# A change to a kernel

A Trainium2 kernel in Tile. Each change is traced through the code before it is run; then its result is given, and at the end why.

## The inputs

From the reference program:

~~~python
D_MODEL = 2048
BATCH = 1
SEQ = 256
DEPTH = 1
DILATED_GROUPS = ((128, 1), (512, 4), (2048, 16))
N_ATTN_GROUPS = len(DILATED_GROUPS)
HEADS_PER_GROUP = 4
HEAD_DIM = 128
N_ATTN_HEADS = N_ATTN_GROUPS * HEADS_PER_GROUP
QKV_W = N_ATTN_HEADS * HEAD_DIM
ATTN_OUT = HEADS_PER_GROUP * HEAD_DIM
REL_BUCKETS = 32
REL_MAX_DIST = 2048
D_INNER = 2 * D_MODEL
SSM_HEAD_DIM = 64
SSM_HEADS = D_INNER // SSM_HEAD_DIM
SSM_GROUPS = 8
HEADS_PER_SSM_GROUP = SSM_HEADS // SSM_GROUPS
D_STATE = 128
CONV_K = 4
CHUNK = 128
CONV_DIM = D_INNER + 2 * SSM_GROUPS * D_STATE
D_FF = ((8 * D_MODEL // 3 + 255) // 256) * 256
SPLITS = (QKV_W, QKV_W, QKV_W, D_INNER, CONV_DIM, SSM_HEADS, D_MODEL, D_MODEL)
N_IN = sum(SPLITS)
EPS = 1e-6
BRANCH_WIDTH = D_MODEL // 2
N_BRANCH = 3
PLE_DIM = 256
NORM_EPS = 1e-6
LRU_BLOCK = 64
LRU_BLOCKS = BRANCH_WIDTH // LRU_BLOCK
CONV_WIDTH = 4
LRU_C = 8.0
NSA_HEADS = BRANCH_WIDTH // HEAD_DIM
NSA_KV_HEADS = 2
CMP_BLOCK = 32
CMP_STRIDE = 16
def setup_inputs(seed=0):
    out = dict(first_inputs(seed))
    for name, value in second_inputs(seed + 1).items():
        if name != "x":
            out[name + "_2"] = value
    return out
def setup_inputs(seed=0):
    import zlib
    import numpy as np
    out = dict(_drawn_inputs(seed))
    spreads = {}
    factors = {'b_mod': 3.621,
     'conv_b': 8.0,
     'd_skip': 4.404,
     'ssm_norm_w': 3.161,
     'conv_b_2': 2.744,
     'lru_ba_2': 52.161,
     'lru_bx_2': 22.084,
     'cmp_pos_2': 8.0,
     'nsa_q_gain_2': 8.0,
     'nsa_k_gain_2': 8.0,
     'fox_q_gain_2': 8.0,
     'fox_k_gain_2': 8.0}
    for name, (base, spread) in spreads.items():
        noise = np.random.default_rng([zlib.crc32(name.encode()), seed]).standard_normal(out[name].shape)
        drawn = base * np.exp(spread * noise) if base else spread * noise
        out[name] = jnp.asarray(drawn.astype(out[name].dtype))
    for name, factor in factors.items():
        out[name] = (out[name] * factor).astype(out[name].dtype)
    return out
~~~

## The kernel

This version passes the check below. Parts that the changes do not touch are left out, as marked.

~~~python
import math
from collections import deque
import numpy as np
import concourse.bacc as bacc
import concourse.bass as bass
import concourse.tile as tile
from concourse import mybir
from concourse.bass_utils import run_bass_kernel_spmd
F32 = mybir.dt.float32
F32R = mybir.dt.float32r
ACT = mybir.ActivationFunctionType
ALU = mybir.AluOpType
AX = mybir.AxisListType
D = 2048
S = 256
NEG = -1.0e30
EPS = 1e-6
BLOCKS2 = [("lx", 0), ("lg", 0), ("lx", 1), ("lg", 1), ("cmp", 0), ("kk", 0), ("vv", 0),
           ("nq", 0), ("ng", 0), ("nq", 1), ("ng", 1)] \
    + [(n, h) for h in range(2) for n in ("fq", "fk", "fv", "fgt")]
CMP_AT = {("vv", 0): 0, ("nq", 0): 1}
B2 = {k: i for i, k in enumerate(BLOCKS2)}
FFN_PARTS = ((0, 4), (4, 8), (8, 11))
RAW_BUFS, HL_BUFS, SPLIT_AHEAD = 4, 5, 3
START_GROUPS = ((2, 4), (4, 6), (6, 8))
H_STEPS = 10
NSA_W, FOX_W, ATT_W = 2, 4, 2
GATE_LAG, DT_LAG, BIAS_LAG = 12, 6, 4
SSM_PACE, SSM_BG, MERGE_BG, FFN_BG, BLK2_BG = 3, 3, 2, 2, 2
FIRST_AHEAD = 3
FIRST_STEPS = (2, 2, 1, 1, 1, 2, 1, 1, 1, 1, 2, 2, 2, 1, 1, 1, 1, 1)
class WeightStream:
    def __init__(self, nc, raw_pool, hl_pool):
        self.nc, self.raw_pool, self.hl_pool = nc, raw_pool, hl_pool
        self.units, self.raw, self.hl = [], {}, {}
        self.n_dma = self.n_split = self.u = 0
    def add(self, name, ap):
        self.units.append((name, ap))
    def _dma(self, upto):
        while self.n_dma <= upto and self.n_dma < len(self.units):
            ap = self.units[self.n_dma][1]
            t = self.raw_pool.tile([128, 1024], F32, name="wraw")
            v = t.rearrange("p (k n) -> p k n", n=ap.shape[2])
            self.nc.sync.dma_start(v, ap)
            self.raw[self.n_dma] = t
            self.n_dma += 1
    def _split(self):
        i = self.n_split
        self._dma(i)
        raw = self.raw.pop(i)
        hi = self.hl_pool.tile([128, 1024], F32R, name="whi")
        lo = self.hl_pool.tile([128, 1024], F32R, name="wlo")
        self.nc.scalar.activation(hi, raw, ACT.Copy)
        self.nc.vector.tensor_tensor(lo, raw, hi.bitcast(F32), op=ALU.subtract)
        n = self.units[i][1].shape[2]
        self.hl[i] = tuple(t.rearrange("p (k n) -> p k n", n=n) for t in (hi, lo))
        self._dma(i + RAW_BUFS)
        self.n_split += 1
    def next(self, name):
        assert self.units[self.u][0] == name, (self.units[self.u][0], name)
        while self.n_split <= self.u + SPLIT_AHEAD and self.n_split < len(self.units):
            self._split()
        return self._take()
    def ahead(self, n):
        self._dma(n - 1)
    def _take(self):
        r = self.hl.pop(self.u)
        self.u += 1
        return r
def build(tc, a, dbg=None):
    nc = tc.nc
    dbg = dbg or {}
    def dump(name, ap):
        if name in dbg:
            nc.gpsimd.dma_start(dbg[name], ap)
    from contextlib import ExitStack
    with ExitStack() as es:
        def pool(name, bufs, **kw):
            return es.enter_context(tc.tile_pool(name=name, bufs=bufs, **kw))
        cp = pool("const", 1)
        rawp = pool("raw", RAW_BUFS)
        hlp = pool("hl", HL_BUFS)
        s8p = pool("s8", 10)
        s4p = pool("s4", 11)
        s2p = pool("s2", 6)
        smp = pool("sm", 14)
        pmp = pool("pm", 4, space=bass.MemoryType.PSUM)
        pqp = pool("pq", 4, space=bass.MemoryType.PSUM)
        drp = pool("dr", 1, space=bass.MemoryType.DRAM)
        def s8(shape, dtype=F32):
            return s8p.tile(shape, dtype, name="s8", padded_shape=None)
        def s4(shape, dtype=F32):
            return s4p.tile(shape, dtype, name="s4")
        def s2(shape, dtype=F32):
            return s2p.tile(shape, dtype, name="s2")
        def sm(shape, dtype=F32):
            return smp.tile(shape, dtype, name="sm")
        def pm():
            return pmp.tile([128, 512], F32, name="pm")
        def pq():
            return pqp.tile([128, 512], F32, name="pq")
        def mm(o, l, r, start=True, stop=True):
            nc.tensor.matmul(o, l, r, start=start, stop=stop, skip_group_check=True)
        act = nc.scalar.activation
        last_dve = [None]
        def tt(o, x, y, op):
            last_dve[0] = nc.vector.tensor_tensor(o, x, y, op=op).ins
        def ts(o, x, s1, op0, s2_=None, op1=None):
            if op1 is None:
                nc.vector.tensor_scalar(o, x, s1, None, op0=op0)
            else:
                nc.vector.tensor_scalar(o, x, s1, s2_, op0=op0, op1=op1)
        def stt(o, x, s1, y, op0, op1):
            nc.vector.scalar_tensor_tensor(o, x, s1, y, op0=op0, op1=op1)
        def bc(ap, n):
            return ap.unsqueeze(2).broadcast_to([ap.shape[0], ap.shape[1], n])
        def rows(dram_ap, offset, n):
            return bass.AP(tensor=dram_ap.tensor, offset=dram_ap.offset + offset, ap=[[0, 128], [1, n]])
        gates = []
        def gate(ap):
            t = cp.tile([128, 1], F32, name=f"gate{len(gates)}")
            gates.append(nc.gpsimd.tensor_copy(t, ap).ins)
        def gdma(o, i):
            if gates:
                with tc.issue_after(gates[-1]):
                    nc.gpsimd.dma_start(o, i)
            else:
                nc.gpsimd.dma_start(o, i)
        def const(name, shape, dma=None):
            t = cp.tile(shape, F32, name="c_" + name)
            (dma or gdma)(t, a[name])
            return t
        ccol = const("c_col", [128, 16], nc.scalar.dma_start)
        bmod_col = const("bmod_col", [128, 6, 16], nc.scalar.dma_start)
        n1w = const("n1w", [128, 16], nc.scalar.dma_start)
        xres = [s8([128, D]) for _ in range(2)]
        for t in range(2):
            nc.scalar.dma_start(xres[t], a["x"][t * 128:(t + 1) * 128, :])
        ident = const("ident", [128, 128], nc.scalar.dma_start)
        ones_w = cp.tile([128, 256], F32, name="ones")
        nc.vector.memset(ones_w, 1.0)
        ones = ones_w[:, 0:128]
        epst = cp.tile([128, 1], F32, name="epst")
        nc.vector.memset(epst, EPS)
        csil = cp.tile([128, 16], F32, name="csil")
        act(csil, ccol, ACT.Silu)
        bsc1 = cp.tile([128, 2, 16], F32, name="bsc1")
        ts(bsc1[:, 0, :], bmod_col[:, 1, :], 1.0, ALU.add)
        ts(bsc1[:, 1, :], bmod_col[:, 4, :], 1.0, ALU.add)
        ws = WeightStream(nc, rawp, hlp)
        def plan(name, ap, idx=()):
            for i in idx:
                ap = ap[i]
            if len(ap.shape) == 3:
                ws.add(name, ap)
            else:
                for kc in range(ap.shape[0]):
                    ws.add(name, ap[kc])
        for k0, k1 in START_GROUPS:
            for b in range(9):
                for kp in range(k0, k1):
                    plan("qkv", a["win"], (b, kp))
        plan("dt", a["win_dt"])
        for hb in range(2):
# ... lines 165 to 174 left out
        for nb in range(4):
            plan("ga", a["win"], (29 + 2 * nb,))
            plan("ap", a["wap"], (nb,))
            if nb == 0:
                for n2 in range(4):
# ... lines 180 to 212 left out
        def advance(q):
            while q:
                try:
                    next(q[0])
                    return
                except StopIteration:
                    q.popleft()
        def step():
            pace["n"] += 1
            if pace["n"] % pace["background"] == 0:
                advance(background)
            for _ in range(pace["jobs"]):
                advance(jobs)
        def finish(q=jobs):
            while q:
                advance(q)
        def together(*gens):
            gens = deque(gens)
            while gens:
                try:
                    next(gens[0])
                    gens.rotate(-1)
                except StopIteration:
                    gens.popleft()
                    continue
                yield
        def mm3(ps, lh, ll, rh, rl, start, stop):
            mm(ps, lh, rh, start, False)
            mm(ps, lh, rl, False, False)
            mm(ps, ll, rh, False, stop)
        def unit_a(ps, hl, opnd, k0, start, stop, n=512):
            for t in range(2):
                c = slice(t * 128, t * 128 + 128)
                for j in range(2):
                    xh, xl = opnd(k0 + j)
                    mm3(ps[t][:, 0:n], xh[:, c], xl[:, c], hl[0][:, j, :], hl[1][:, j, :],
                        start and j == 0, stop and j == 1)
        def unit_b(ps, hl, opnd, k0, start, stop):
            for j in range(2):
                xh, xl = opnd(k0 + j)
                for m in range(4):
                    c = slice(m * 128, m * 128 + 128)
                    p = ps[m // 2][:, (m % 2) * 256:(m % 2) * 256 + 256]
                    mm3(p, hl[0][:, j, c], hl[1][:, j, c], xh, xl,
                        start and j == 0 and m % 2 == 0, stop and j == 1)
        def unit_narrow(ps, hl, opnd, k0, start, stop):
            for j in range(8):
                xh, xl = opnd(k0 + j)
                mm3(ps[:, 0:256], hl[0][:, j, :], hl[1][:, j, :], xh, xl, start and j == 0, stop and j == 7)
        def chunk(kind, name, opnd, nk, ps=None, k_first=0, first=True, last=True, beside=None):
            ps = ps or [pm(), pm()]
            f = unit_a if kind == "A" else unit_b
            for k in range(0, nk, 2):
                hl = ws.next(name)
                f(ps, hl, opnd, k_first + k, first and k == 0, last and k + 2 >= nk)
                if beside:
                    beside(k // 2)
                step()
            return ps
        def mtile(ps, m):
            return ps[m // 2][:, (m % 2) * 256:(m % 2) * 256 + 256]
        def hilo(hi, lo, src):
            act(hi, src, ACT.Copy)
            tt(lo, src, hi.bitcast(F32), ALU.subtract)
        def rstd_of(ss, n, width, scale=1.0):
            r = sm([128, 32])[:, 0:n]
            act(r, ss, ACT.Sqrt, bias=epst, scale=1.0 / width)
            nc.vector.reciprocal(r, r)
            if scale != 1.0:
                ts(r, r, scale, ALU.mult)
            return r
        def table(func, after):
            act(sm([128, 1]), after, func)
        def scaled(u, x, nb, r):
            n = 256 if nb == 0 else 512
            for c in range(0, 512, n):
                for t in range(2):
                    ts(u[:, t, c:c + n], x[t][:, nb * 512 + c:nb * 512 + c + n], r[:, t:t + 1], ALU.mult)
        class Operand:
            def __init__(self, nk, slots="s8"):
                self.t = {}
                self.slots = slots
            def alloc(self, q):
                if q not in self.t:
                    if self.slots == "s8":
                        t = s8([128, 2, 4, 256], F32R)
                        self.t[q] = (t[:, 0], t[:, 1])
                    else:
                        self.t[q] = (s4([128, 4, 256], F32R), s4([128, 4, 256], F32R))
            def hi(self, k, n=1):
                self.alloc(k // 4)
                h = self.t[k // 4][0]
                return h[:, k % 4, :] if n == 1 else h[:, k % 4:k % 4 + n, :]
            def lo(self, k, n=1):
                self.alloc(k // 4)
                l_ = self.t[k // 4][1]
                return l_[:, k % 4, :] if n == 1 else l_[:, k % 4:k % 4 + n, :]
            def __call__(self, k):
                return self.hi(k), self.lo(k)
        def to_operand(src, op, k0, nk, gain=None, shift=None, keep=None, both=False):
            for k in range(0, nk, 2):
                ps = pq()
                for j in range(2):
                    for t in range(2):
                        nc.tensor.transpose(ps[:, j * 256 + t * 128:j * 256 + t * 128 + 128],
                                            src(t)[:, (k + j) * 128:(k + j + 1) * 128], ident)
                pv = ps.rearrange("p (j t) -> p j t", j=2)
                if gain is None:
                    hilo(op.hi(k0 + k, 2), op.lo(k0 + k, 2), pv)
                else:
                    hf = s2([128, 2, 256])
                    for j in range(2):
                        kk = k0 + k + j
                        if shift is None and both and j:
                            ts(hf[:, j], pv[:, j], gain[:, kk:kk + 1], ALU.mult)
                        elif shift is None:
                            act(hf[:, j], pv[:, j], ACT.Copy, scale=gain[:, kk:kk + 1])
                        elif j == 0 or not both:
                            act(hf[:, j], pv[:, j], ACT.Identity, scale=gain[:, kk:kk + 1], bias=shift[:, kk:kk + 1])
                        else:
                            ts(hf[:, j], pv[:, j], gain[:, kk:kk + 1], ALU.mult, shift[:, kk:kk + 1], ALU.add)
                    if keep is not None:
                        keep.append(hf)
                    hilo(op.hi(k0 + k, 2), op.lo(k0 + k, 2), hf)
                yield
        ss = sm([128, 32])
        for t in range(2):
            junk = s8([128, D])
            act(junk, xres[t], ACT.Square, accum_out=ss[:, t:t + 1])
        r1 = rstd_of(ss[:, 0:2], 2, D)
        for t in range(2):
            ts(xres[t], xres[t], r1[:, t:t + 1], ALU.mult)
        gain1 = cp.tile([128, 16], F32, name="gain1")
        shift1 = cp.tile([128, 16], F32, name="shift1")
        hT = Operand(16)
        qk = [s8([128, 2, 4, 256]) for _ in range(3)]
        vtok = [s4([128, 2, 512]) for _ in range(3)]
        def mod_acc(acc, raw, k0, nk):
            for k in range(nk):
                if k0 + k == 0:
                    ts(acc, raw[:, k, :], csil[:, 0:1], ALU.mult)
                else:
                    stt(acc, raw[:, k, :], csil[:, k0 + k:k0 + k + 1], acc, ALU.mult, ALU.add)
        made = [0]
        def job_h(kp, keep=None):
            acc = s2([128, 512])
            for kc in range(8):
                raw = s4([128, 2, 512])
                nc.sync.dma_start(raw, a["wmod_s"][kp, kc])
                mod_acc(acc, raw, 2 * kc, 2)
                yield
            pc = pq()
            for j in range(4):
                mm(pc[:, j:j + 1], acc[:, j * 128:(j + 1) * 128], ones[:, 0:1])
            ks = slice(2 * kp, 2 * kp + 2)
            tt(gain1[:, ks], pc[:, 0:2], bsc1[:, 0, ks], ALU.add)
            tt(gain1[:, ks], gain1[:, ks], n1w[:, ks], ALU.mult)
            tt(shift1[:, ks], pc[:, 2:4], bmod_col[:, 0, ks], ALU.add)
            yield from to_operand(lambda t: xres[t][:, kp * 256:(kp + 1) * 256], hT, kp * 2, 2, gain1, shift1, keep, both=kp < 1)
            made[0] = kp + 1
        def qkv_dst(b, i):
            if b < 6:
                return qk[b % 3][:, b // 3, 2 * i:2 * i + 2, :].rearrange("p m t -> p (m t)")
            return vtok[b - 6][:, i, :]
        n_first = 9 * START_GROUPS[0][0]
        first = [None] * n_first
        def load_first(i):
            if i < n_first:
                first[i] = hlp.tile([128, 2, 512], F32, name=("whi", "wlo")[i % 2])
                nc.sync.dma_start(first[i], a["win"][i % 9][i // 9])
        keep = []
        with tc.high_priority():
# ... lines 385 to 391 left out
        for i in range(n_first):
# ... lines 393 to 401 left out
            for j in range(2):
                x, w = keep[kp][:, j], first[i][:, j]
                for m in range(4):
                    if b < 6:
                        mm(ps[m // 2][:, (m % 2) * 256:(m % 2) * 256 + 256], w[:, m * 128:(m + 1) * 128], x,
                           j == 0 and m % 2 == 0, j == 1)
                    elif m < 2:
                        mm(ps[m], x[:, m * 128:(m + 1) * 128], w, j == 0 and (b < 8 or kp == 0), j == 1 and b < 8)
            for h in range(2):
                if b == 8:
                    pass
                elif kp == 0:
                    act(qkv_dst(b, h), ps[h], ACT.Copy)
                else:
                    tt(qkv_dst(b, h), ps[h], qkv_dst(b, h), ALU.add)
        n = 0
        for i, (k0, k1) in enumerate(START_GROUPS):
            while made[0] < k1:
                advance(background)
            if k0 == 2:
                gate(hT.hi(3)[:, 0:1].bitcast(F32))
            more = (START_GROUPS[i + 1][1] - made[0]) * H_STEPS if i + 1 < len(START_GROUPS) else 0
            units, n = 9 * (k1 - k0), 0
            for b in range(9):
                ps = whole if b == 8 else [pm(), pm()]
                for kp in range(k0, k1):
                    (unit_b if b < 6 else unit_a)(ps, ws.next("qkv"), hT, 2 * kp, kp == k0 and b < 8,
                                                  kp == 7 if b == 8 else kp == k1 - 1)
                    n += 1
                    for _ in range(more * n // units - more * (n - 1) // units):
                        advance(background)
                for i_ in range(2):
                    if b < 8:
                        tt(qkv_dst(b, i_), ps[i_], qkv_dst(b, i_), ALU.add)
                    elif k1 == 8:
                        act(qkv_dst(b, i_), ps[i_], ACT.Copy)
        dump("hT", hT.t[0][0].bitcast(F32))
        tri = const("tri", [128, 128])
        flip = const("flip", [128, 128])
        convw = const("convw", [128, 48, 5])
        n2w = const("n2w", [128, 16])
        snw = const("snw", [128, 32])
        def small(name, shape):
            return cp.tile(shape, F32, name=name)
        pdt = pq()
        for k in (0, 8):
            unit_narrow(pdt, ws.next("dt"), hT, k, k == 0, k == 8)
        dt = small("dt", [128, 2, 64])
        acum = small("acum", [128, 2, 64])
        expa = small("expa", [128, 64])
        decay = small("decay", [128, 64])
        dsk = small("dsk", [128, 64])
        gdma(dsk, rows(a["d_skip"], 0, 64))
        aT_d = drp.tile([64, 256], F32, name="aT_d")
        def softplus_parts(z, e):
            act(e, z, ACT.Abs)
            act(e, e, ACT.Exp, scale=-1.0)
            act(e, e, ACT.Ln, bias=1.0)
        def job_dt():
            dtb = sm([64, 2])
            gdma(dtb, a["dtab"])
            z = s2([64, 256])
            ts(z, pdt[0:64, 0:256], dtb[:, 0:1], ALU.add)
            e = s2([64, 256])
            softplus_parts(z, e)
            ea = sm([64, 1])
            act(ea, dtb[:, 1:2], ACT.Exp)
            yield
            stt(z, z, 0.0, e, ALU.max, ALU.add)
            ts(e, z, ea, ALU.mult, -1.0, ALU.mult)
            aT = s2([64, 256])
            for c in range(2):
                cs = slice(c * 128, c * 128 + 128)
                nc.vector.tensor_tensor_scan(aT[:, cs], ones_w[0:64, 0:128], e[:, cs], 0.0, op0=ALU.mult, op1=ALU.add)
            gdma(aT_d, aT)
            act(e[:, 0:128], aT[:, 0:128], ACT.Exp, scale=-1.0, bias=aT[:, 127:128])
            act(e[:, 128:256], aT[:, 128:256], ACT.Exp)
            for _ in range(DT_LAG):
                yield
            pt = pq()
            for i, src in enumerate((z, aT, e)):
                for c in range(2):
                    nc.tensor.transpose(pt[:, (2 * i + c) * 64:(2 * i + c + 1) * 64], src[:, c * 128:(c + 1) * 128],
                                        ident[0:64, 0:64])
            pv = pt.rearrange("p (i h) -> p i h", h=64)
            nc.vector.tensor_copy(dt, pv[:, 0:2])
            nc.vector.tensor_copy(acum, pv[:, 2:4])
            nc.vector.tensor_copy(decay, pv[:, 4])
            nc.vector.tensor_copy(expa, pv[:, 5])
            yield
        biasT = []
        vec_d = drp.tile([3, 4, 384], F32, name="vec_d")
        hankel = {}
        def job_hankel(g):
            relb = sm([32, 4])
            gdma(relb, a["rel_bias"][:, g * 4:(g + 1) * 4])
            oh = s2([32, 384])
            gdma(oh, a["onehot"][g])
            bm = s2([4, 384])
            gdma(bm, a["bmask"][g])
            pv = pq()
            mm(pv[0:4, 0:384], relb, oh)
            vec = s2([4, 384])
            tt(vec, pv[0:4, 0:384], bm, ALU.add)
            gdma(vec_d[g], vec)
            hankel[g] = s4([128, 4, 256])
            vd = vec_d[g]
            gdma(hankel[g], bass.AP(tensor=vd.tensor, offset=vd.offset, ap=[[1, 128], [384, 4], [1, 256]]))
            yield
        def job_bias(g, lag):
            for _ in range(lag):
                yield
            bt = s4([128, 4, 256])
            for h in range(0, 4, 2):
                pv = pq()
                mm(pv, flip, hankel[g][:, h:h + 2, :].rearrange("p h j -> p (h j)"))
                act(bt[:, h:h + 2, :], pv.rearrange("p (h j) -> p h j", h=2), ACT.Copy)
                yield
            del hankel[g]
            biasT.append(bt)
        for j in (job_dt(), job_hankel(0), job_hankel(1), job_bias(0, BIAS_LAG), job_hankel(2), job_bias(1, BIAS_LAG), job_bias(2, BIAS_LAG)):
            jobs.append(j)
        gain2 = cp.tile([128, 16], F32, name="gain2")
        shift2 = cp.tile([128, 16], F32, name="shift2")
        def job_mod_cols(which):
            for b in range(4):
                blk = (0 if which == "sc" else 4) + b
                acc = s2([128, 512])
                for kc in range(8):
                    raw = s4([128, 2, 512])
                    nc.sync.dma_start(raw, a["wmod_r"][blk, kc])
                    mod_acc(acc, raw, 2 * kc, 2)
                    yield
                pc = pq()
                for j in range(4):
                    mm(pc[:, j:j + 1], acc[:, j * 128:(j + 1) * 128], ones[:, 0:1])
                ks = slice(b * 4, b * 4 + 4)
                if which == "sc":
                    tt(gain2[:, ks], pc[:, 0:4], bsc1[:, 1, ks], ALU.add)
                    tt(gain2[:, ks], gain2[:, ks], n2w[:, ks], ALU.mult)
                else:
                    tt(shift2[:, ks], pc[:, 0:4], bmod_col[:, 3, ks], ALU.add)
                yield
        rows_made = {"g1": 0, "g2": 0}
        def need_row(which, b):
            while rows_made[which] <= b:
                advance(background)
        def job_mod_row(which, out, slot):
            base, off = (8, 2 * D) if which == "g1" else (12, 5 * D)
            for b in range(4):
                acc = s2([128, 512])
                for kc in range(8):
                    raw = slot([128, 2, 512])
                    nc.sync.dma_start(raw, a["wmod_r"][base + b, kc])
                    mod_acc(acc, raw, 2 * kc, 2)
                    yield
                bb = s2([128, 512])
                gdma(bb, rows(a["b_mod"], off + b * 512, 512))
                pc = pq()
                mm(pc, ones, acc)
                tt(out[:, b * 512:(b + 1) * 512], pc, bb, ALU.add)
                rows_made[which] = b + 1
                yield
        background.append(job_mod_cols("sc"))
        background.append(job_mod_cols("sh"))
        attnT = Operand(4)
        att_scale = 1.0 / math.sqrt(128.0)
        def job_attn(h):
            pT = [s4([128, 3, 128]), s4([128, 6, 128])]
            for t in range(2):
                ns = 128 * (t + 1)
                L = s4([128, 3, 256])[:, :, 0:ns]
                for g in range(3):
                    ps = pq()
                    mm(ps[:, 0:ns], qk[g][:, 0, h, t * 128:(t + 1) * 128], qk[g][:, 1, h, 0:ns])
                    stt(L[:, g, :], ps[:, 0:ns], att_scale, biasT[g][:, h, 256 - ns:256], ALU.mult, ALU.add)
                    yield
                m = sm([128, 1])
                nc.vector.tensor_reduce(m, L, axis=AX.XY, op=ALU.max, negate=True)
                s_ = sm([128, 1])
                act(L, L, ACT.Exp, bias=m, accum_out=s_)
                nc.vector.reciprocal(s_, s_)
                ts(L, L, s_, ALU.mult)
                yield
                nblk = 3 * (t + 1)
                for b0 in range(0, nblk, 3):
                    ps = pq()
                    for b in range(b0, b0 + 3):
                        g, sb = b // (t + 1), b % (t + 1)
                        nc.tensor.transpose(ps[:, (b - b0) * 128:(b - b0 + 1) * 128],
                                            L[:, g, sb * 128:(sb + 1) * 128], ident)
                    act(pT[t][:, b0:b0 + 3, :], ps[:, 0:384].rearrange("p (b t) -> p b t", b=3), ACT.Copy)
                    yield
            po = pq()
            for t in range(2):
                nblk = 3 * (t + 1)
                for b in range(nblk):
                    g, sb = b // (t + 1), b % (t + 1)
                    mm(po[:, t * 128:(t + 1) * 128], vtok[g][:, sb, h * 128:(h + 1) * 128], pT[t][:, b, :],
                       b == 0, b == nblk - 1)
                yield
            hilo(attnT.hi(h), attnT.lo(h), po[:, 0:256])
            yield
        def conv_silu(ps, ch0, outt):
            for m in range(4):
                p = mtile(ps, m)
                w = convw[:, ch0 + m, :]
                act(outt[:, m, :], p, ACT.Identity, bias=w[:, 4:5], scale=w[:, 3:4])
                for sft in (1, 2, 3):
                    stt(outt[:, m, sft:256], p[:, 0:256 - sft], w[:, 3 - sft:4 - sft], outt[:, m, sft:256],
                        ALU.mult, ALU.add)
            act(outt, outt, ACT.Silu)
        sacc = [None, None]
        yT = {}
        def job_ssm(g, BCT, btm, xsT, box):
# ... lines 617 to 619 left out
            for c in range(2):
                t_ = s4([128, 8, 128])
                gdma(t_, bass.AP(tensor=aT_d.tensor, offset=aT_d.offset + g * 8 * 256 + c * 128,
                                                ap=[[0, 128], [256, 8], [1, 128]]))
                abc.append(t_)
            xdt = s4([128, 2, 512])
            y = s4([128, 2, 512])
            for t in range(2):
                ps = pq()
                for m in range(4):
                    nc.tensor.transpose(ps[:, m * 128:(m + 1) * 128], xsT[:, m, t * 128:(t + 1) * 128], ident)
                pv = ps.rearrange("p (h e) -> p h e", h=8)
                tt(xdt[:, t, :].rearrange("p (h e) -> p h e", h=8), pv, bc(dt[:, t, hs], 64), ALU.mult)
                tt(y[:, t, :].rearrange("p (h e) -> p h e", h=8), pv, bc(dsk[:, hs], 64), ALU.mult)
                yield
            pcb = pq()
            for c in range(2):
                cs = slice(c * 128, c * 128 + 128)
                mm(pcb[:, cs], BCT[:, 0, gg, cs], BCT[:, 1, gg, cs])
            cbm = s2([128, 2, 128])
            tt(cbm, pcb[:, 0:256].rearrange("p (c t) -> p c t", c=2),
               tri.unsqueeze(1).broadcast_to([128, 2, 128]), ALU.mult)
            xdec = s2([128, 8, 64])
            tt(xdec, xdt[:, 0, :].rearrange("p (h e) -> p h e", h=8), bc(decay[:, hs], 64), ALU.mult)
            yield
            pst = pq()
            mm(pst, btm[:, gg, :], xdec.rearrange("p h e -> p (h e)"))
            st = s2([128, 512])
            act(st, pst, ACT.Copy)
            yield
            for c in range(2):
                cs = slice(c * 128, c * 128 + 128)
                M = abc[c]
                for h in range(8):
                    ts(M[:, h, :], M[:, h, :], acum[:, c, g * 8 + h:g * 8 + h + 1], ALU.subtract, 0.0, ALU.min)
                    if h % 4 == 3:
                        yield
                act(M, M, ACT.Exp)
                tt(M, M, cbm[:, c, :].unsqueeze(1).broadcast_to([128, 8, 128]), ALU.mult)
                yield
                py = pq()
                for h in range(8):
                    mm(py[:, h * 64:(h + 1) * 64], M[:, h, :], xdt[:, c, h * 64:(h + 1) * 64])
                tt(y[:, c, :], py, y[:, c, :], ALU.add)
                yield
                if c == 1:
                    pf = pq()
                    mm(pf, BCT[:, 1, gg, 128:256], st)
                    yo = s2([128, 8, 64])
                    tt(yo, pf.rearrange("p (h e) -> p h e", h=8), bc(expa[:, hs], 64), ALU.mult)
# ... lines 670 to 680 left out
            for t in range(2):
                ts(y[:, t, :], y[:, t, :], rs[:, t:t + 1], ALU.mult)
            yield
            o = Operand(4)
            yT[g] = o
            yield from to_operand(lambda t: y[:, t, :], o, 0, 4, snw[:, g * 4:g * 4 + 4], None)
        def ssm_proj(g):
            for nb in range(4):
                ps = chunk("A", "sp", yT[g], 4)
                for t in range(2):
                    d = sacc[t][:, nb * 512:(nb + 1) * 512]
                    if g == 0:
                        act(d, ps[t], ACT.Copy)
                    else:
                        tt(d, ps[t], d, ALU.add)
            del yT[g]
        for h in range(0, 4, ATT_W):
            jobs.append(together(*(job_attn(h + i) for i in range(ATT_W))))
        BCTs = {}
        for hb in range(2):
            BCT = s8([128, 2, 4, 256])
# ... lines 702 to 704 left out
            def job_btm(BCT=BCT, btm=btm):
                ps = pq()
                for j in range(4):
                    nc.tensor.transpose(ps[:, j * 128:(j + 1) * 128], BCT[:, 0, j, 0:128], ident)
                nc.vector.tensor_copy(btm, ps.rearrange("p (j n) -> p j n", j=4))
                yield
# ... lines 711 to 738 left out
        for t in range(2):
            gdma(x1[t], a["x"][t * 128:(t + 1) * 128, :])
        pace["background"] = MERGE_BG
        mT = Operand(16, "s4")
        def sigmoid_psum(ps, bias_off=None):
            sg = s4([128, 2, 512])
            if bias_off is None:
                for t in range(2):
                    act(sg[:, t, :], ps[t], ACT.Sigmoid)
            else:
                bb = s2([128, 512])
                gdma(bb, rows(a["b_in2"], bias_off, 512))
                for t in range(2):
                    tt(sg[:, t, :], ps[t], bb, ALU.add)
                act(sg, sg, ACT.Sigmoid)
            return sg
        for nb in range(4):
            cs = slice(nb * 512, nb * 512 + 512)
            sga = sigmoid_psum(chunk("A", "ga", hT, 16))
            ps = chunk("A", "ap", attnT, 4)
            for t in range(2):
                tt(sga[:, t, :], ps[t], sga[:, t, :], ALU.mult)
# ... lines 761 to 780 left out
        def row_rstd(ssq, n):
            s_ = sm([128, 32])
            nc.vector.tensor_reduce(s_[:, 0:n], ssq[:, 0:4 * n].rearrange("p (t b) -> p t b", b=4),
                                    axis=AX.X, op=ALU.add)
            return s_[:, 0:n]
# ... lines 786 to 795 left out
        def job_lam():
            e = sm([128, 8])
            softplus_parts(lru_cols[0][:, 2, :], e)
            ng = sm([128, 8])
            ts(ng, lru_cols[0][:, 2, :], -1.0, ALU.mult)
            stt(e, ng, 0.0, e, ALU.max, ALU.add)
            ts(spl[:, 0, :], e, -4.0, ALU.mult)
            ts(spl[:, 1, :], e, -8.0, ALU.mult)
            yield
# ... lines 805 to 858 left out
        e_d = drp.tile([2, 128, D], F32, name="e_d")
# ... lines 860 to 893 left out
        x3_d = drp.tile([2, 128, D], F32, name="x3_d")
# ... lines 895 to 905 left out
        def bias_evac(ps, blk, outt, func=ACT.Identity):
            for m in range(4):
                act(outt[:, m, :], mtile(ps, m), func, bias=bin2c[:, blk, m:m + 1])
        bgate = small("bgate", [128, 2, 24])
        cfox = small("cfox", [128, 2, 8])
        cT_d = drp.tile([8, 256], F32, name="cT_d")
        def job_gates(psm):
# ... lines 913 to 916 left out
            T = s2([64, 256])
# ... lines 918 to 1017 left out
            def f(lq):
                while kv not in win:
                    advance(jobs)
                hi, lo, ph = win[kv]
                wh, wl = ws.next("cw")
                for j in range(4):
                    l_ = lq * 4 + j
                    mm3(ph[0:32, 0:256], hi[:, l_, :], lo[:, l_, :], wh[:, j, :], wl[:, j, :], l_ == 0, l_ == 31)
                if lq == 7:
                    hs_ = s2([32, 256])
                    act(hs_, ph[0:32, 0:256], ACT.Silu)
                    win[kv] = hs_
# ... lines 1030 to 1065 left out
        def v_evac(ps, blk):
            vt = s4([128, 2, 512])
            bb = s2([128, 512])
            gdma(bb, rows(a["b_in2"], blk * 512, 512))
            for t in range(2):
                tt(vt[:, t, :], ps[t], bb, ALU.add)
            return vt
        def job_q(qT, dst):
            sq = s4([128, 4, 256])
            act(sq, qT, ACT.Square)
            ps = pq()
            for t in range(2):
                for h in range(4):
                    mm(ps[:, t * 4 + h:t * 4 + h + 1], sq[:, h, t * 128:(t + 1) * 128], ones[:, 0:1])
            yield
            r = rstd_of(ps[:, 0:8], 8, 128, att_scale)
            nc.vector.tensor_copy(dst, r.rearrange("p (t h) -> p t h", t=2))
            yield
# ... lines 1084 to 1102 left out
        def fm_block(name, half, func=ACT.Identity, beside=None):
            ps = chunk("B", name, hnT, 16, beside=beside)
            t_ = s4([128, 4, 256])
            bias_evac(ps, B2[name, half], t_, func)
            return t_
        def softmax_rows(L, n):
            m = sm([128, 4])
            nc.vector.tensor_reduce(m[:, 0:n], L, axis=AX.X, op=ALU.max, negate=True)
            s_ = sm([128, 4])
            for i in range(n):
                act(L[:, i, :], L[:, i, :], ACT.Exp, bias=m[:, i:i + 1], accum_out=s_[:, i:i + 1])
            return s_
# ... lines 1115 to 1119 left out
        def job_nsa(h, q_, rq, sg):
            kv, hh = h // 4, h % 4
            pT = s4([128, 6, 128])
            pcT = smp.tile([16, 2, 128], F32, name="pcT", bufs=2)
            for t in range(2):
# ... lines 1125 to 1127 left out
                L = s2([128, 2, 256])[:, :, 0:ns]
# ... lines 1129 to 1154 left out
                for b in range(nb_):
                    i, sb = b // (t + 1), b % (t + 1)
                    nc.tensor.transpose(ps[:, b * 128:(b + 1) * 128], L[:, i, sb * 128:(sb + 1) * 128], ident)
                act(pT[:, 2 * t:2 * t + nb_, :], ps[:, 0:nb_ * 128].rearrange("p (b t) -> p b t", b=nb_), ACT.Copy)
                ps = pq()
                nc.tensor.transpose(ps[0:16, 0:128], Lc, ident)
                nc.vector.tensor_copy(pcT[:, t, :], ps[0:16, 0:128])
                yield
            po = pq()
            for t in range(2):
                nb_ = 2 * (t + 1)
                o = po[:, t * 128:(t + 1) * 128]
                for b in range(nb_):
                    i, sb = b // (t + 1), b % (t + 1)
                    mm(o, vvt[:, sb, i * 256 + kv * 128:i * 256 + kv * 128 + 128], pT[:, 2 * t + b, :], b == 0, False)
                mm(o, vc[0:16, kv, :], pcT[:, t, :], False, True)
            yield
            yv = s2([128, 256])
            tt(yv, po[:, 0:256], sg[:, hh, :], ALU.mult)
            hilo(yB.hi(h), yB.lo(h), yv)
            yield
        for half in range(2):
# ... lines 1177 to 1184 left out
        def job_fox(h, q_, rq, k_, v_, negc, sg):
            hh = h % 4
            pT = s2([128, 3, 128])
            for t in range(2):
                ns = 128 * (t + 1)
                ps = pq()
                mm(ps[:, 0:ns], q_[:, hh, t * 128:(t + 1) * 128], k_[:, hh, 0:ns])
                L = s2([128, 1, 256])[:, :, 0:ns]
                stt(L[:, 0, :], negc[:, hh, 0:ns], cfox[:, t, h:h + 1], causal[:, 256 - ns:256], ALU.add, ALU.add)
                stt(L[:, 0, :], ps[:, 0:ns], rq[:, t, hh:hh + 1], L[:, 0, :], ALU.mult, ALU.add)
                yield
                s_ = softmax_rows(L, 1)[:, 0:1]
                ts(s_, s_, 1e-30, ALU.max)
                nc.vector.reciprocal(s_, s_)
                ts(L[:, 0, :], L[:, 0, :], s_, ALU.mult)
                yield
                ps = pq()
                for b in range(t + 1):
                    nc.tensor.transpose(ps[:, b * 128:(b + 1) * 128], L[:, 0, b * 128:(b + 1) * 128], ident)
                act(pT[:, t:2 * t + 1, :], ps[:, 0:ns].rearrange("p (b t) -> p b t", b=t + 1), ACT.Copy)
                yield
            po = pq()
            for t in range(2):
                for b in range(t + 1):
                    mm(po[:, t * 128:(t + 1) * 128], v_[:, b, hh * 128:(hh + 1) * 128], pT[:, t + b, :],
                       b == 0, b == t)
            yield
            yv = s2([128, 256])
            tt(yv, po[:, 0:256], sg[:, hh, :], ALU.mult)
            hilo(yC.hi(h), yC.lo(h), yv)
            yield
        for half in range(2):
            negc = s4([128, 4, 256])
            gdma(negc, bass.AP(tensor=cT_d.tensor, offset=cT_d.offset + half * 1024,
                                              ap=[[0, 128], [1, 1024]]))
            q_ = fm_block("fq", half)
            rq = small(f"rqf{half}", [128, 2, 4])
# ... lines 1222 to 1245 left out
        for t in range(2):
            gdma(h_res[t], x3_d[t])
        finish()
        hT2 = Operand(16)
# ... lines 1250 to 1256 left out
        for t in range(2):
            gdma(e[t], e_d[t])
        for nb in range(4):
            if nb == 0:
# ... lines 1261 to 1272 left out
def _blocks(w, cols=None, kk=2):
    if cols is not None:
        w = w[:, cols]
    k, n = w.shape
    return np.ascontiguousarray(w.reshape(k // (128 * kk), kk, 128, n // 512, 512).transpose(3, 0, 2, 1, 4))
def _narrow(w, cols):
    return np.ascontiguousarray(w[:, cols].reshape(2, 8, 128, 128).transpose(0, 2, 1, 3))
def _cols(v, n=128):
    v = v.reshape(v.shape[:-1] + (-1, n))
    return np.ascontiguousarray(np.moveaxis(v, -1, 0))
def _bucket(dist):
    exact = 16
    n = np.maximum(dist, 1).astype(np.float32)
    large = exact + (np.log(n / np.float32(exact)) / np.float32(math.log(2048 / exact)) * np.float32(16)).astype(np.int32)
    return np.where(dist < exact, dist, np.minimum(large, 31))
def layout(x, c, rel_bias, norm1_w, norm2_w, w_mod, b_mod, w_in, conv_w, conv_b, dt_bias, a_log, d_skip,
# ... lines 1289 to 1318 left out
    o["win_dt"] = _narrow(wi, np.tile(ar(d0, d0 + 64), 2))
    o["convw"] = np.ascontiguousarray(np.concatenate([conv_w[0], conv_b], axis=0).reshape(5, 48, 128).transpose(2, 1, 0))
    o["dtab"] = np.stack([dt_bias[0], a_log[0]], axis=1)
    o["d_skip"] = d_skip[0]
    o["snw"] = _cols(ssm_norm_w[0])
    o["wap"] = _blocks(w_attn_proj[0])
    o["wsp"] = np.ascontiguousarray(w_ssm_proj[0].reshape(8, 2, 2, 128, 4, 512).transpose(0, 4, 1, 3, 2, 5))
    o["wout"] = _blocks(w_out[0])
    fc = np.concatenate([np.concatenate([ar(j * 512, j * 512 + 512), ar(5632 + j * 512, 5632 + j * 512 + 512)])
                         for j in range(11)])
    o["wffi"] = _blocks(w_ffn_in[0], fc)
    o["wffo"] = np.ascontiguousarray(w_ffn_out[0].reshape(11, 2, 2, 128, 4, 512).transpose(0, 4, 1, 3, 2, 5))
    off = {}
    st = 0
# ... lines 1333 to 1351 left out
    sc = np.concatenate([ff, ff, ff, ff, ar(off["bg"], off["bg"] + 24), ff])
    o["win2_s"] = _narrow(w_in_2[0], np.tile(sc, 2))
    o["b_small"] = b_in_2[0][sc][:, None]
    o["b_in2"] = b_in_2[0][cols]
    o["bin2c"] = np.ascontiguousarray(b_in_2[0][cols[:19 * 512]].reshape(19, 4, 128).transpose(2, 0, 1))
    o["convw2"] = np.ascontiguousarray(np.concatenate([conv_w_2[0], conv_b_2], axis=0).reshape(5, 8, 128).transpose(2, 1, 0))
    o["lwa"] = np.ascontiguousarray(lru_wa_2[0].reshape(8, 2, 64, 64).transpose(1, 2, 0, 3))
    o["lwx"] = np.ascontiguousarray(lru_wx_2[0].reshape(8, 2, 64, 64).transpose(1, 2, 0, 3))
    o["lrub"] = _cols(np.stack([lru_ba_2[0], lru_bx_2[0], lru_lambda_2[0]]))
    o["cw1"] = np.ascontiguousarray(cmp_w1_2[0].reshape(2, 8, 4, 128, 256).transpose(0, 1, 3, 2, 4))
    o["cw2"] = np.ascontiguousarray(cmp_w2_2[0].reshape(2, 2, 128, 128).transpose(2, 0, 1, 3))
    o["cpos"] = np.ascontiguousarray(cmp_pos_2[0].transpose(2, 0, 1))
    o["gains2"] = np.stack([nsa_q_gain_2[0], nsa_k_gain_2[0], fox_q_gain_2[0], fox_k_gain_2[0]], axis=1)
    o["wbr"] = np.stack([_blocks(w_branch_2[0, i]) for i in range(3)], axis=1)
    o["wout2"] = _blocks(w_out_2[0])
    o["wpg"] = _blocks(w_ple_gate_2[0])
    o["wple"] = _blocks(w_ple_2[0])[:, 0]
    o["pT"] = np.ascontiguousarray(p_2[0, 0].T.reshape(2, 128, 256).transpose(1, 0, 2))
    o["ple_gain"] = ple_gain_2[0]
    f = np.float32
    o["ident"] = np.eye(128, dtype=f)
    o["flip"] = np.ascontiguousarray(np.eye(128, dtype=f)[::-1])
    o["tri"] = np.triu(np.ones((128, 128), f))
    p_, j_ = ar(128)[:, None], ar(256)[None, :]
    o["causal"] = np.where(p_ + 128 - j_ >= 0, f(0), f(NEG)).astype(f)
    ends = 16 * ar(16) + 31
    cm = np.where((ends[None, None] <= (ar(2)[None, :, None] * 128 + ar(128)[:, None, None])) & (ar(16) < 15), f(0), f(NEG))
    o["cmask"] = cm.astype(f)
    d = 255 - ar(384)
    oh, bm = [], []
    for win, dil in ((128, 1), (512, 4), (2048, 16)):
        ok = (d >= 0) & (d % dil == 0) & (d <= 128 * dil)
        oh.append(((_bucket(np.maximum(d, 0))[None, :] == ar(32)[:, None]) & ok[None]).astype(f))
        bm.append(np.tile(np.where(ok, f(0), f(NEG)), (4, 1)))
    o["onehot"], o["bmask"] = np.stack(oh), np.stack(bm).astype(f)
    return {k: np.ascontiguousarray(v) for k, v in o.items()}
def kernel(**inputs):
    o = layout(**{k: np.asarray(v) for k, v in inputs.items()})
    nc = bacc.Bacc("TRN2", target_bir_lowering=False, num_devices=1)
    aps = {k: nc.dram_tensor(f"in_{k}", v.shape, mybir.dt.from_np(v.dtype), kind="ExternalInput").ap()
           for k, v in o.items()}
    aps["out"] = nc.dram_tensor("out_dram", (S, D), F32, kind="ExternalOutput").ap()
    with tile.TileContext(nc) as tc:
        build(tc, aps)
    r = run_bass_kernel_spmd(nc, [{f"in_{k}": v for k, v in o.items()}], core_ids=[0])
    return r.results[0]["out_dram"].reshape(1, S, D)
~~~

## The check

Each version is built for the chip and then run in the instruction-level simulator with its race detector on. The run must end, and the outputs must be finite and agree with the reference within bounds. A version can fail by a data race, a semaphore race, a deadlock, NaN or inf, wrong values, a read of memory that it has not written, or a refusal by the build. The simulator fills memory that was never written with NaN and refuses most reads of bytes that still belong to an earlier tile. Tile gives a tile its slot at its first write; tiles of one tag take their slots in the order in which the code first writes them, while other ready work may be reordered; a deadlock over slots is found when the kernel is built.

## Change 1, to the kernel above

~~~diff
--- before.py
+++ after.py
@@ -21,7 +21,7 @@
 CMP_AT = {("vv", 0): 0, ("nq", 0): 1}
 B2 = {k: i for i, k in enumerate(BLOCKS2)}
 FFN_PARTS = ((0, 4), (4, 8), (8, 11))
-RAW_BUFS, HL_BUFS, SPLIT_AHEAD = 4, 5, 3
+RAW_BUFS, HL_BUFS, SPLIT_AHEAD = 4, 6, 4
 START_GROUPS = ((2, 4), (4, 6), (6, 8))
 H_STEPS = 10
 NSA_W, FOX_W, ATT_W = 2, 4, 2
@@ -81,7 +81,7 @@
         rawp = pool("raw", RAW_BUFS)
         hlp = pool("hl", HL_BUFS)
         s8p = pool("s8", 10)
-        s4p = pool("s4", 11)
+        s4p = pool("s4", 9)
         s2p = pool("s2", 6)
         smp = pool("sm", 14)
         pmp = pool("pm", 4, space=bass.MemoryType.PSUM)
~~~

### Trace

1. The diff, hunk by hunk.
 - Hunk 1: `HL_BUFS` goes 5→6 and `SPLIT_AHEAD` 3→4. It touches tags `whi` and `wlo` (4096 B per partition each) and the lookahead in `WeightStream.next`.
 - Hunk 2: the `s4` pool goes 11→9. Each slot is 4096 B per partition (`[128,2,512]`, `[128,4,256]`). Users include `vtok`, the `mod_acc` raws, `hankel`, `bt`, `pT`, `L`, `t_`, `xdt`, `y` and `sg`.

2. Space. Hunk 1 adds one slot to each of two tags, 2×4096 = 8192 B. Hunk 2 removes 2×4096 = 8192 B. Net growth is 0 B, so no allocation refusal follows.

3. Does the longer lookahead exhaust `whi`/`wlo`? The line is `while self.n_split <= self.u + SPLIT_AHEAD`.
 - At u=0 it splits units 0..4, five pairs in six slots. At u=1 it splits unit 5, the sixth pair. At u=2 unit 6 needs a slot; unit 0 was read by matmuls already traced, and these need neither unit 6 nor any later one.
 - A middle trip u holds u..u+4 plus u-1 while its matmuls drain: six of six. At the end `n_split < len(self.units)` stops it.
 - Raw tiles: `_split` calls `_dma(i + RAW_BUFS)` after both reads of raw i are traced, so the fourth-next raw reuses a slot whose readers precede it. Closed.
 - `load_first` also uses these tags; its prefetch lines are partly left out, but more slots do not tighten it.

4. Does `s4` at 9 survive the start and the bias jobs?
 - `vtok` holds at most 3 throughout. In `job_h` and `job_mod_cols` each raw is freed after its two `mod_acc` steps.
 - Jobs run in queue order: hankel 0, hankel 1, bias 0, hankel 2, bias 1, bias 2. Holdings: 3+2 = 5, with `bt`0 6; hankel 0 goes, hankel 2 comes, 6; `bt`1 makes 7; hankel 1 goes, `bt`2 makes 7. Raws have two slots left. This closes.

5. Does `s4` survive attention? The line is `jobs.append(together(*(job_attn(h + i) for i in range(ATT_W))))` with ATT_W=2, so heads 0 and 1 (a, b) alternate at each yield.
 - Held across the whole pair: 3 `vtok`, since `vtok[g][:, sb, h * 128:...]` is read by heads 2 and 3 too, and 3 `biasT`, since `biasT[g][:, h, ...]` is read again by heads 2 and 3. That is 6, leaving 3 of 9.
 - `pT` is created by `s4(...)` at entry but takes a slot only at `act(pT[t][:, b0:b0 + 3, :], ...)`.
 - First-write order for the pair: La(t0), Lb(t0), pTa[0], pTb[0], La(t1), Lb(t1), pTa[1], pTb[1].

6. Running it with 3 free slots.
 - La(t0), Lb(t0) and pTa[0] fill them. a's single t=0 batch of transposes ends La(t0), so pTb[0] gets its slot. b's batch ends Lb(t0), so La(t1) gets that one.
 - Held now: 3 `vtok`, 3 `biasT`, pTa[0], pTb[0], La(t1) = 9. Lb(t1) is next, at b's `stt(L[:, g, :], ps[:, 0:ns], ...)` for g=0.

7. Can any of the nine be released before Lb(t1)?
 - `vtok` and `biasT`: no, heads 2 and 3 read them.
 - pTa[0] and pTb[0]: their readers are the matmuls into `po = pq()`, whose first write follows the t=1 transposes in the code. Tag `pq` is first written in code order, and b's t=1 transpose tiles come before either `po`. Those transposes read Lb(t1).
 - La(t1): at t=1 nblk=6, so there are two batches, b0=0 and b0=3. The alternation makes the `pq` order a b0=0, b b0=0, a b0=3. a's second batch stands behind b's first, which needs Lb(t1). The first evacuation also writes pTa[1], which stands behind Lb(t1) in tag `s4`.
 - b's three score tiles also sit unread in `pq` (4 slots), as their only readers write Lb(t1).
 So every release waits on Lb(t1), and Lb(t1) waits on a release. Background raws from `mod_cols` only compete for the same slots.

8. Is this a product of the new count? At 11, five slots remain: pTa[0], pTb[0], La(t1), Lb(t1), pTa[1] all fit. pTb[1] then waits for La(t1), which a's second batch releases without pTb[1], given that b's first transpose tile is in `pq`. The cycle does not form there.

9. Among the remaining places, `job_ssm` (partly left out) holds two `t_`, `xdt` and `y` at least; the total cannot be formed from the printed lines. No operand or engine changes.

10. Weighing: steps 2 to 4 close. Step 7 is a slot cycle independent of schedule, in the first attention pair, to be found while slots are assigned at build. The forecast is a deadlock.

Verdict before the run: it deadlocks (chance of passing: 4 in 100).

### Result

The version deadlocked.

~~~text
DeadlockException: Deadlock detected!
Tile s4_2985 (needed by I-2988, InstTensorScalarPtr from kernel.py::114) is waiting for a slot of tag 's4' (without tag= or offset=, a tile's tag is its name) of pool 's4' (bufs=9); all of that tag's slots are held by s4_120, s4_121, s4_122, s4_2592, s4_2710, s4_2800, s4_2807, s4_2843, s4_2981.
Tile pm_3810 (needed by I-3818, InstMatmult from kernel.py::103) is waiting for a slot of tag 'pm' (without tag= or offset=, a tile's tag is its name) of pool 'pm' (bufs=4); all of that tag's slots are held by pm_3270, pm_3271, pm_3546, pm_3547.
Tile whi_3876 (needed by I-3878, InstActivation from kernel.py::53) is waiting for a slot of tag 'whi' (without tag= or offset=, a tile's tag is its name) of pool 'hl' (bufs=6); all of that tag's slots are held by whi_3695, whi_3718, whi_3740, whi_3758, whi_3812, whi_3846.
Tile wraw_3880 (needed by I-3881, InstDMACopy from kernel.py::44) is waiting for a slot of tag 'wraw' (without tag= or offset=, a tile's tag is its name) of pool 'raw' (bufs=4); all of that tag's slots are held by wraw_3744, wraw_3762, wraw_3816, wraw_3850.
If the tiles on a line above must be live at the same time, raise bufs= for their tag or give some of them another tag.
  line 1394, in kernel: with tile.TileContext(nc) as tc:
~~~

## Trying a fix

Step 7 found it. I-2988 is the `stt` write that needs s4_2985, Lb(t1). The nine holders are `vtok` (s4_120 to s4_122), three `biasT`, two `pT` and La(t1). The `pm`, `whi` and `wraw` lines follow. `s4` must return to 11, paid from another pool.

~~~diff
--- before.py
+++ after.py
@@ -22,5 +22,5 @@
 B2 = {k: i for i, k in enumerate(BLOCKS2)}
 FFN_PARTS = ((0, 4), (4, 8), (8, 11))
-RAW_BUFS, HL_BUFS, SPLIT_AHEAD = 4, 6, 4
+RAW_BUFS, HL_BUFS, SPLIT_AHEAD = 2, 6, 4
 START_GROUPS = ((2, 4), (4, 6), (6, 8))
 H_STEPS = 10
@@ -82,5 +82,5 @@
         hlp = pool("hl", HL_BUFS)
         s8p = pool("s8", 10)
-        s4p = pool("s4", 9)
+        s4p = pool("s4", 11)
         s2p = pool("s2", 6)
         smp = pool("sm", 14)
~~~

Step 8 shows that eleven slots carry the attention pair, and later `s4` users get back their passing count. Two fewer `wraw` slots free 8192 B, exactly what two `s4` slots take. `_split` reads raw i before it requests raw i+2, so two raws suffice; a larger initial request only waits for the first split. The six weight pairs and lookahead 4 stay. The risk is a left-out line that uses `rawp` or relies on four raws. Chance of passing: 85 in 100.

The patched version passed the check.

The run confirms that `s4` at 11 with `RAW_BUFS` at 2 builds and passes; it was not run on a chip. "`s4` must return to 11" overstates: by the counting of steps 6 to 8, 10 would carry this pair, though the count says nothing of the later `s4` users. The patch cures the fault but undoes hunk 2. It keeps six pairs and lookahead 4, while raw loads now reach unit u+6, against u+7 before the change. No run tested either hunk alone.

## Why change 1 failed

The deciding rule is the stated one: tiles of one tag are first written in code order. The message reports the wait and the nine held slots; the order comes from the code. Before the change, two more `s4` slots let both t=1 `L` tiles stand beside both `pT[0]`. With both `L` written, the second transpose batches could free an `L` for a `pT[1]`.

On a chip. The build stops while the instructions are being ordered, so no program exists and nothing reaches a chip.

The trace in hindsight. The forecast was right, and step 7 decided it. Steps 3 and 4 hold for the lines they cover.

The six held `whi` tiles in the message do not overturn step 3, since `s4` and `pm` are also stalled there; the patched version passes with the same `HL_BUFS` and `SPLIT_AHEAD`. Step 9 left the `job_ssm` total open because its lines are partly left out. The patched version passes with 11 `s4` slots, which does not settle whether 9 would serve there.

To carry over. When the slot count of a shared tag is cut, list the tiles that later jobs still read, then walk the interleaved generators' first writes in code order. Where no slot is free, check that at least one held tile can be released without the next first write, counting also the waits that come from the order of a second tag such as `pq`.
